# A change to a kernel

A Trainium2 kernel in Tile for eight cores. Each change is traced through the code before it is run; then its result is given, and at the end why.

## The inputs

From the reference program:

~~~python
D_MODEL = 1024
BATCH = 1
SEQ = 128
DEPTH = 1
DEC_BATCH = 1
DEC_SEQ = 512
PAST_LEN = 128
GRID_W = 64
FFT_GROUPS = 4
FFT_GC = 128
FFT_W = FFT_GROUPS * FFT_GC
SGU_GROUPS = 4
SGU_GC = 128
SGU_W = SGU_GROUPS * SGU_GC
SGU_CHUNK = 128
GLA_H = 4
GLA_DK = 128
GLA_DV = 256
GLA_LR = 16
GLA_GATE_NORM = 16.0
GLA_CHUNK = 64
D_FF = 2816
N_BRANCH = 3
N_ADA = 6
LN_EPS = 1e-5
SPLITS = [FFT_W, SGU_W, SGU_W, GLA_H * GLA_DK, GLA_H * GLA_DK, GLA_H * GLA_DV, GLA_H * GLA_DV, 2 * GLA_LR, N_BRANCH * D_MODEL]
D_IN = sum(SPLITS)
kernel_name = "hybrid_fourier_sgu_gla_diffusion_step"
_first_inputs = setup_float32
_narrow_inputs = setup_float32
~~~

The reference program's inputs, by name, type and shape, before any split over the cores:

~~~text
x_prompt: bfloat16 [1, 128, 1024]
x_sample: bfloat16 [1, 512, 1024]
state_gla: bfloat16 [1, 1, 2, 4, 128, 256]
c: bfloat16 [1, 1024]
c_ctx: bfloat16 [1024]
w_in: bfloat16 [1, 1024, 7712]
b_merge: bfloat16 [1, 3, 1024]
w_fft_out: bfloat16 [1, 512, 1024]
sgu_g: bfloat16 [1, 512]
sgu_ws: bfloat16 [1, 4, 128, 128]
sgu_b: bfloat16 [1, 4, 128]
w_sgu_out: bfloat16 [1, 512, 1024]
gla_w2: bfloat16 [1, 2, 16, 512]
gla_b: bfloat16 [1, 2, 512]
gla_norm_g: bfloat16 [1, 256]
w_gla_out: bfloat16 [1, 1024, 1024]
w_o: bfloat16 [1, 1024, 1024]
ln1_g: bfloat16 [1, 1024]
ln1_b: bfloat16 [1, 1024]
w_ada: bfloat16 [1, 1024, 6144]
b_ada: bfloat16 [1, 6144]
w_up: bfloat16 [1, 1024, 5632]
w_dw: bfloat16 [1, 3, 3, 2816]
b_dw: bfloat16 [1, 2816]
w_down: bfloat16 [1, 2816, 1024]
ln2_g: bfloat16 [1, 1024]
ln2_b: bfloat16 [1, 1024]
~~~

## The kernel

This version passes the check below. Parts that the changes do not touch are left out, as marked.

~~~python
import numpy as np
import concourse.bass as bass
from concourse import mybir
from concourse.libnrt import PhysicalAddress, get_dma_mask_from_physical, logical_to_physical_core_id
ALL = ("core_a", "core_b", "hbm")
PAIR = ("core_a", "core_b")
G8 = [list(range(8))]
BF = mybir.dt.bfloat16
F32 = mybir.dt.float32
A = mybir.AluOpType
ACT = mybir.ActivationFunctionType
EPS = 1e-5
ALPHA = 2.0 ** 0.25
I32 = mybir.dt.int32
def input_shard_spec():
    return {
        "x_prompt": (None, ALL, None),
        "x_sample": (None, ALL, None),
        "c": (None, ALL),
        "c_ctx": (ALL,),
        "w_ada": (None, ALL, None),
        "sgu_ws": (None, PAIR, None, None),
        "sgu_b": (None, PAIR, None),
        "sgu_g": (None, ALL),
        "gla_w2": (None, None, None, PAIR),
        "gla_b": (None, None, PAIR),
        "gla_norm_g": (None, "hbm"),
        "state_gla": (None, None, None, PAIR, None, "hbm"),
        "b_merge": (None, None, ALL),
        "w_dw": (None, None, None, ALL),
        "b_dw": (None, ALL),
        "w_down": (None, ALL, None),
    }
def _consts(b16):
    m = np.arange(128)[:, None]
    l = np.arange(128)[None, :]
    same = (m // 64) == (l // 64)
    mf = (same & (m <= l)).astype(np.float32)
    mb = (same & (m >= l)).astype(np.float32)
    cc = np.zeros((128, 8, 128), np.float32)
    cc[:, 0] = np.eye(128)
    cc[:, 1] = mf / 16.0
    cc[:, 2] = mb / 16.0
    cc[:, 3] = mf
    cc[:, 4] = mb
    cc[0, 5] = 1.0
    hi = np.float32(b16(ALPHA))
    cc[:, 6] = np.eye(128) * hi
    cc[:, 7] = np.eye(128) * (ALPHA - hi)
    c = np.arange(128)
    ang = 2 * np.pi * np.outer(c, c) / 128
    cs = np.zeros((2, 128, 128), np.float32)
    for s in range(2):
        cs[s, :, 0:64] = np.cos(ang)[:, 64 * s:64 * s + 64] / np.sqrt(128)
        cs[s, :, 64:128] = np.sin(ang)[:, 64 * s:64 * s + 64] / np.sqrt(128)
    t = np.arange(512)
    a5 = 2 * np.pi * (np.outer(t, t) % 512) / 512
    dft = np.zeros((128, 2, 4, 512), np.float32)
    dft[:, 0] = (np.cos(a5) / np.sqrt(512)).reshape(4, 128, 512).transpose(1, 0, 2)
    dft[:, 1] = (-np.sin(a5) / np.sqrt(512)).reshape(4, 128, 512).transpose(1, 0, 2)
    dfp = np.zeros((128, 2, 128), np.float32)
    dfp[:, 0] = np.cos(ang) / np.sqrt(128)
    dfp[:, 1] = -np.sin(ang) / np.sqrt(128)
    rsel = np.zeros((128, 5, 80), np.float32)
    for r in range(8):
        for j in range(16):
            for i in range(5):
                rsel[16 * r + j, i, 16 * i + j] = 1.0
    oh = np.zeros((16, 16, 128), np.float32)
    for k in range(16):
        oh[k, k, :] = 1.0
    return cc, cs, dft, dfp, rsel, oh
def kernel(tc, ins, outs):
    nc = tc.nc
    import ml_dtypes
    b16 = ml_dtypes.bfloat16
    last = {}
    def pin(r):
        prev = last.get(r.ins.engine)
        if prev is not None:
            tc.add_manual_dep(
                r.ins, prev, mybir.DependencyInfo(mybir.DependencyClass.NoSync, mybir.DependencyReason.DATA), reason="program order")
        last[r.ins.engine] = r.ins.name
        return r
    class Ordered:
        def __init__(self, eng):
            self.eng = eng
        def __getattr__(self, name):
            f = getattr(self.eng, name)
            def call(*a, **k):
                return pin(f(*a, **k))
            return call
    v_, s_, g_, t_ = [Ordered(e) for e in (nc.vector, nc.scalar, nc.gpsimd, nc.tensor)]
    cc_np, cs_np, dft_np, dfp_np, rsel_np, oh_np = _consts(b16)
    cc_d = nc.inline_tensor(cc_np.astype(b16), name="c_misc")
    cs_d = nc.inline_tensor(cs_np.astype(b16), name="c_cs")
# ... lines 97 to 104 left out
    with tc.sbuf_pool(name="sb", bufs=1) as sb, tc.psum_pool(name="ps", bufs=1) as ps:
        share = dict(
            xnr="R10b", xT0="ocs", xn0="R2f", ocr="R10b", yr="R10b", hT="R10c", part="R10c",
            w_uas="ada2", w_ugs0="w_vv", w_ugs1="S0", h2pr="R2h", rmr1="R8a", dft="R8a", dg="R8a", afr="R5c", h2r0="R5c", ubr="R5d", h2r1="R5d",
            eP0="E0", gel0="E0", eP1="E1", gel1="E1", eN0="E2", gel2="E2", eN1="E3", act0="E3", qT="E4", act1="E4", kT="E5", act2="E5", sm0="sm0", tr="E8", nrm="nrm", ors="E8", rc="E9", mT="E9", fT="E6", afs="E6", o2="E7", ubs="E7",
            w_g0="R2h", w_os0="R2h", w_g1="R2i", w_os1="R2i", w_r="R2j", gb10="R2j", w_f="R2k", gb11="R2k",
            ada1="R4a", ap_="R4a",
# ... lines 112 to 115 left out
        def T(shape, dt, name):
            return sb.tile(shape, dt, name=name, tag=share.get(name, name))
        def big(name):
            return ps.tile([128, 1024], F32, tag="big", bufs=2, name=name)
        def sm(name, dt=F32):
            return ps.tile([128, 512] if dt == F32 else [128, 1024], dt, tag="sm", bufs=4, name=name)
        def act(out, in_, func, **k):
            return s_.activation(out, in_, func, **k)
        flight = []
        def ld(dst, src, after=None, limit=3.0):
            r = pin(nc.sync.dma_start(out=dst, in_=src))
            n = dst.dtype_size() if hasattr(dst, "dtype_size") else 2
            row = dst.shape[-1] * n
            tot = n
            for e in dst.shape:
                tot *= e
            est = tot / (330.0 if row >= 512 else 180.0) / 1000.0
            dep, ahead = None, 0.0
            for prev, e in reversed(flight):
                if ahead >= limit:
                    dep = prev
                    break
                ahead += e
            for d in (dep, after):
                if d is not None:
                    tc.add_manual_dep(
                        r.ins, d.ins.name,
                        mybir.DependencyInfo(mybir.DependencyClass.Sync, mybir.DependencyReason.DATA), reason="load order")
            flight.append((r, est))
            return r
        def wcols(dst, w, col, n, k0=0, k1=8, **k):
            ld(dst, w[0, 128 * k0:128 * k1, bass.ds(col, n)].rearrange("(k p) c -> p k c", p=128), **k)
        eps_t = T([128, 1], F32, "eps_t")
        v_.memset(eps_t[:], EPS)
# ... lines 150 to 156 left out
        xo = T([80, 1024], BF, "xo")
        def first(eng, dst, src):
            pin(eng.dma_start(out=dst, in_=src))
        first(nc.sync, xo[0:64, :], xs[0, :, :])
        first(nc.scalar, xo[64:80, :], xp[0, :, :])
# ... lines 162 to 178 left out
        CT = (128, 128, 96)
        one_t = T([128, 1], BF, "one_t")
        v_.memset(one_t[:], 1.0)
        def rsqrt_act(dst, var):
            act(dst, var, ACT.Abs_reciprocal_sqrt, bias=eps_t[0:var.shape[0], :])
        def rsqrt_pool(dst, src, pre=1.0):
            v_.tensor_scalar(dst, src, pre, EPS, A.mult, A.add)
            g_.tensor_tensor(dst, dst, mhalf[0:dst.shape[0], 0:dst.shape[1]], A.pow)
        def wide(name, use_big=False):
            if use_big:
                return [(big(name), 0, 640)]
            return [(sm(name + "a"), 0, 512), (sm(name + "b"), 512, 640)]
        def part_of(p, a, b):
            for t, c0, c1 in p:
                if c0 <= a and b <= c1:
                    return t[:, a - c0:b - c0]
            raise AssertionError
        def each(p, f):
            for t, c0, c1 in p:
                f(t[:, 0:c1 - c0], slice(c0, c1))
        def send(col, d, s, sem, **kw):
            inc = col.remote_dma_broadcast_einops(d, s, remote_sem=sem, **kw)
            pin(col.last_trigger)
            return inc
        def exchange(pairs, stream=None, **kw):
            with tc.collective(replica_groups=G8, shared_outs=[d for d, _ in pairs], sems=len(pairs), stream=stream) as col:
                for (d, s), sem in zip(pairs, col.sems):
                    inc = send(col, d, s, sem, **kw)
                    col.wait_inc(sem, inc, acquire=[d])
        def moments(t, name):
            st = T([80, 2, 6], F32, "st_" + name)
            mv = T([80, 2], F32, "mv_" + name)
            for h in range(2):
                v_.bn_stats(st[:, h, :], t[h])
            v_.bn_aggr(mv[:], st[:].rearrange("p a b -> p (a b)"))
            return mv
# ... lines 215 to 219 left out
        csl = T([128, 2], BF, "csl")
        v_.tensor_scalar(ce[:], ce[:], 0.5, 0.5, A.mult, A.add)
        v_.tensor_mul(csl[:], ce[:], cT[:])
        bT = T([128, 48], F32, "bT")
        def mods_mm(adat, nq, name):
            pm = sm("pm_" + name)
            for q in range(nq):
                t_.matmul(pm[:, 2 * q:2 * q + 2], lhsT=adat[:, 128 * q:128 * q + 128], rhs=csl[:], start=True, stop=True)
            mo = T([128, nq, 2], F32, "mo_" + name)
            v_.tensor_copy(mo[:], pm[:, 0:2 * nq].rearrange("p (q c) -> p q c", c=2))
            rmr = T([128, 8, nq, 2], F32, "rmr" + name)
            return mo, rmr
        def mods_sum(rmr, nq, boff, name):
            red = T([128, nq, 2], F32, "rd" + name)
            v_.tensor_reduce(red[:], rmr[:].rearrange("p r q c -> p q c r"), mybir.AxisListType.X, A.add)
            v_.tensor_tensor(red[:], red[:], bT[:, boff:boff + nq].unsqueeze(2).to_broadcast([128, nq, 2]), A.add)
            return red
        xn0 = T([80, 1024], BF, "xn0")
        for h in range(2):
            sl = slice(512 * h, 512 * h + 512)
            v_.tensor_scalar(xn0[:, sl], xo[:, sl], mv0[:, 0:1], rs0[:], A.subtract, A.mult)
        mo1, rmr1 = mods_mm(ada1, 16, "1")
        exchange([(rmr1[:], mo1[:])], repeat="R p q c -> S p R q c")
        act(xo[:], xo[:], ACT.Copy, scale=ALPHA)
        xT0 = T([128, 2, 4, 80], BF, "xT0")
        xnr = T([128, 2, 8, 4, 80], BF, "xnr")
        pt0 = []
        for h in range(2):
            pt0.append(sm("pt0", BF))
            for k in range(4):
                t_.transpose(pt0[h][:, 80 * k:80 * k + 80], xn0[:, 512 * h + 128 * k:512 * h + 128 * k + 128], ident[0:80, 0:80])
        v_.tensor_copy(xT0[:, 0], pt0[0][:, 0:320].rearrange("p (k t) -> p k t", k=4))
        x_sent = act(xT0[:, 1], pt0[1][:, 0:320].rearrange("p (k t) -> p k t", k=4), ACT.Copy)
        exchange([(xnr[:, h], xT0[:, h]) for h in range(2)], "o", repeat="R p k f -> S p R k f")
        pt = sm("pt", BF)
        t_.transpose(pt[:, 0:48], brow[:], ident[0:48, 0:48])
        v_.tensor_copy(bT[:], pt[:, 0:48])
        v_.tensor_scalar_add(bT[:, 8:16], bT[:, 8:16], 1.0)
        w_k = T([128, 8, 128], BF, "w_k")
        wcols(w_k[:], w_in, pair * 128 + 2048, 128, after=x_sent)
        ld(cst[:, 1:8, :], cc_d[:, 1:8, :])
        ld(w2t[64:80, 0:128], ins["gla_w2"][0, 0, :, :])
        ld(w2t[80:96, 128:256], ins["gla_w2"][0, 1, :, :])
        ld(w2t[96:97, :], ins["gla_b"][0, :, :].rearrange("(o d) k -> o (d k)", o=1))
        ld(vrow[0:3, :], ins["b_merge"][0, :, :])
        ld(vrow[3:4, :], ins["gla_norm_g"][:, :])
        w_vv = T([128, 8, 192], BF, "w_vv")
        wcols(w_vv[:, :, 64:192], w_in, pid * 128 + 2560, 128)
        wcols(w_vv[:, :, 0:64], w_in, pid * 64 + 1024, 64)
        w_q = T([128, 8, 128], BF, "w_q")
        wcols(w_q[:], w_in, pair * 128 + 1536, 128)
        s0 = T([128, 2, 128], BF, "s0")
        ld(s0[:], ins["state_gla"][0, 0, :, 0, :, :].rearrange("d k v -> k d v"))
        w_r = T([128, 8, 128], BF, "w_r")
        wcols(w_r[:], w_in, pid * 128 + 3584, 128)
        w_f = T([128, 8, 128], BF, "w_f")
        wcols(w_f[:], w_in, pair * 128, 128)
        cst2 = T([128, 128], BF, "cst2")
        ld(cst2[:], cs_d[bass.ds(half, 1), :, :].rearrange("o p c -> (o p) c"))
        wsg = T([128, 128], BF, "wsg")
        ld(wsg[:], ins["sgu_ws"][0, 0, :, :])
        sgb = T([1, 128], BF, "sgb")
        ld(sgb[:], ins["sgu_b"][0, :, :])
        sgg = T([128, 64], BF, "sgg")
        ld(sgg[:], ins["sgu_g"][0:1, :].to_broadcast([128, 64]))
        dfp = T([128, 2, 128], BF, "dfp")
        ld(dfp[:], dfp_d[:, :, :])
        w_g = [T([128, 8, 128], BF, "w_g%d" % n) for n in range(3)]
        wcols(w_g[0][:], w_in, pid * 128 + 4640, 128)
        wdr = T([10, 352], BF, "wdr")
        ld(wdr[0:9, :], ins["w_dw"][0, :, :, :].rearrange("a b c -> (a b) c"))
        ld(wdr[9:10, :], ins["b_dw"][:, :])
        dft = T([128, 2, 4, 512], BF, "dft")
        ld(dft[:, 0], dft_d[:, 0, :, :])
        ld(dft[:, 1], dft_d[:, 1, :, :])
        ada2 = T([128, 4096], BF, "ada2")
        for h in range(2):
            ld(ada2[:, 2048 * h:2048 * h + 2048], w_ada[0, :, 2048 * h + 2048:2048 * h + 4096])
        for n in (1, 2):
            wcols(w_g[n][:], w_in, pid * 128 + 4640 + 1024 * n, 128)
        oh = T([16, 16, 128], BF, "oh")
        ld(oh[:], oh_d[:, :, :])
        w_o = T([128, 1024], BF, "w_o")
        ld(w_o[:], ins["w_o"][0, bass.ds(pid * 128, 128), :])
        w_fo = T([128, 4, 128], BF, "w_fo")
        w_so = T([128, 4, 128], BF, "w_so")
        w_go = T([128, 8, 128], BF, "w_go")
        for nm, t, j in (("w_sgu_out", w_so, 4), ("w_fft_out", w_fo, 4), ("w_gla_out", w_go, 8)):
            ld(t[:], ins[nm][0, :, bass.ds(pid * 128, 128)].rearrange("(p j) c -> p j c", j=j))
        rsel = T([128, 5, 80], BF, "rsel")
        ld(rsel[:], rsel_d[:, :, :])
        hT = T([128, 8, 640], BF, "hT")
        rm1 = mods_sum(rmr1, 16, 0, "1")
        sc1 = rm1[:, 8:16, :]
        def pmm(p, w, n, k0, k1):
            for k in range(k0, k1):
                for a, b in ((0, 512), (512, 640)):
                    t_.matmul(part_of(p, a, b)[0:n, :], lhsT=w[:, k, :], rhs=hT[:, k, a:b], start=(k == 0), stop=(k == 7))
        def proj(name, w, n=128, use_big=False):
            p = wide(name, use_big)
            pmm(p, w, n, 0, 8)
            return p
        def busy(n, rhs=None):
            pw_ = sm("pw_")
            for _ in range(n):
                t_.matmul(pw_[:, 0:512], lhsT=ident, rhs=cst[:, 0:4, :].rearrange("p a b -> p (a b)") if rhs is None else rhs, start=True, stop=True)
        busy(7, ada1[:, 0:512])
        p_u = wide("p_u", True)
        p_k = wide("p_k", True)
        for k in range(8):
            for f0, n, t0 in ((0, 64, 0), (512, 16, 64)):
                d = hT[:, k, f0:f0 + 8 * n].rearrange("p (r t) -> p r t", r=8)
                x = xnr[:, k // 4, :, k % 4, t0:t0 + n]
                if f0 == 0:
                    v_.tensor_scalar(d, x, sc1[:, k, 0:1], rm1[:, k, 0:1], A.mult, A.add)
                else:
                    act(d, x, ACT.Identity, scale=sc1[:, k, 1:2], bias=rm1[:, k, 1:2])
            pmm(p_u, w_ulr, 96, k, k + 1)
# ... lines 338 to 344 left out
        vv = vvg[:, :, 64:192]
        def vproj(b, mid=None):
            p_v = sm("p_v%d" % b)
            n = 2 if b < 2 else 1
            for i in range(2 * b, 2 * b + n):
                for k in range(8):
                    t_.matmul(p_v[:, 192 * (i % 2):192 * (i % 2) + 192], lhsT=hT[:, k, 128 * i:128 * i + 128], rhs=w_vv[:, k, :], start=(k == 0), stop=(k == 7))
                if mid is not None and i == 2 * b:
                    mid()
            v_.tensor_copy(vvg[:, 2 * b:2 * b + n, :], p_v[:, 0:192 * n].rearrange("p (t f) -> p t f", f=192))
        sp = T([128, 5, 256], BF, "sp")
        pz = big("pz")
        pz4 = sm("pz4")
        for i in range(5):
            o = pz[:, 256 * i:256 * i + 256] if i < 4 else pz4[:, 0:256]
            t_.matmul(o, lhsT=ul[64:97, 128 * i:128 * i + 128], rhs=w2t[64:97, :], start=True, stop=True)
        pmm(p_k, w_k, 128, 3, 8)
# ... lines 362 to 366 left out
        for d in range(2):
            pG.append(big("pG%d" % d))
            for i in range(5):
                t_.matmul(pG[d][:, 128 * i:128 * i + 128], lhsT=sp[:, i, 128 * d:128 * d + 128], rhs=cst[:, 1 + d, :], start=True, stop=True)
            eN.append(T([128, 640], BF, "eN%d" % d))
            eP.append(T([128, 640], BF, "eP%d" % d))
            dec.append(T([128, 10], F32, "dc%d" % d))
            kg.append(T([128, 640], BF, "kg%d" % d))
            act(eN[d][:], pG[d][:, 0:640], ACT.Exp)
        for d in range(2):
            act(eP[d][:], pG[d][:, 0:640], ACT.Exp, scale=-1.0)
            act(dec[d][:], pG[d][:, 0:640].rearrange("p (c l) -> p c l", l=64)[:, :, 63 if d == 0 else 0], ACT.Exp, scale=-1.0)
        for d in range(2):
            v_.tensor_mul(kg[d][:], kT[:], eN[d][:])
        kgt = []
        def ktrans(d):
            pk = sm("pkt", BF)
            for i in range(5):
                t_.transpose(pk[:, 128 * i:128 * i + 128], kg[d][:, 128 * i:128 * i + 128], ident)
            kt_ = T([128, 5, 128], BF, "kgt%d" % d)
            v_.tensor_copy(kt_[:], pk[:, 0:640].rearrange("p (i c) -> p i c", i=5))
            kgt.append(kt_)
        vproj(0)
        ktrans(0)
        vproj(1, lambda: ktrans(1))
        p_q = wide("p_q")
        pmm(p_q, w_q, 128, 0, 1)
        vg = T([128, 5, 64], F32, "vg")
        uT = T([64, 640], BF, "uT")
        act(vg[:], vvg[:, :, 0:64], ACT.Gelu_apprx_tanh)
        qT = T([128, 640], BF, "qT")
        qg, am = [], []
        def qgate(d):
            qg.append(T([128, 640], BF, "qg%d" % d))
            v_.tensor_mul(qg[d][:], qT[:], eP[d][:])
        S = [T([128, 10, 128], BF, "S%d" % d) for d in range(2)]
        W = [T([128, 10, 128], F32, "W%d" % d) for d in range(2)]
        fin = T([128, 2, 128], BF, "fin")
        pU = []
        pUp = [sm("pUp8"), sm("pUp9")]
        for d in range(2):
            pU.append(big("pU%d" % d))
        for cs in ((8, 9, 0, 1, 2, 3), (4, 5, 6, 7)):
            for d in range(2):
                for c in cs:
                    i, b = c // 2, 64 * (c % 2)
                    o = 512 * (c % 2) + 128 * (c // 2)
                    dst = pU[d][:, o:o + 128] if c < 8 else pUp[c - 8][:, 128 * d:128 * d + 128]
                    t_.matmul(dst, lhsT=kgt[d][b:b + 64, i, :], rhs=vv[b:b + 64, i, :], start=True, stop=True)
        pmm(p_q, w_q, 128, 1, 8)
        each(p_q, lambda p, sl: act(qT[:, sl], p, ACT.Copy, scale=128.0 ** -0.5))
        for d in range(2):
            a, b = (8, 9) if d == 0 else (9, 8)
            ua, ub = pUp[a - 8][:, 128 * d:128 * d + 128], pUp[b - 8][:, 128 * d:128 * d + 128]
            v_.tensor_copy(W[d][:, a, :], ua)
            v_.scalar_tensor_tensor(W[d][:, b, :], W[d][:, a, :], dec[d][:, a:a + 1], ub, A.mult, A.add)
        def state(d, c, pc):
            if d == 0:
                act(S[d][:, c, :], W[d][:, pc, :], ACT.Copy, scale=dec[d][:, pc:pc + 1])
            else:
                g_.tensor_scalar(S[d][:, c, :], W[d][:, pc, :], dec[d][:, pc:pc + 1], 0.0, A.mult, A.add)
        def scan(n):
            for d in range(2):
                c = n if d == 0 else 7 - n
                o = 512 * (c % 2) + 128 * (c // 2)
                u = pU[d][:, o:o + 128]
                if n == 0:
                    v_.tensor_tensor(W[d][:, c, :], u, s0[:, d, :], A.add)
                else:
                    pc = c - 1 if d == 0 else c + 1
                    state(d, c, pc)
                    v_.scalar_tensor_tensor(W[d][:, c, :], W[d][:, pc, :], dec[d][:, pc:pc + 1], u, A.mult, A.add)
        def intra(d):
            pA = wide("pA%d" % d)
            for i in range(5):
                sl = slice(128 * i, 128 * i + 128)
                t_.matmul(part_of(pA, 128 * i, 128 * i + 128), lhsT=kg[d][:, sl], rhs=qg[d][:, sl], start=True, stop=True)
            return pA
        def mask(d, pA):
            a_ = T([128, 640], BF, "am%d" % d)
            each(pA, lambda p, sl: v_.tensor_tensor(
                a_[:, sl].rearrange("p (i c) -> p i c", c=128), p.rearrange("p (i c) -> p i c", c=128),
                cst[:, 3 + d, :].unsqueeze(1).to_broadcast([128, (sl.stop - sl.start) // 128, 128]), A.mult))
            am.append(a_)
        tg = []
        def gate(n, p_g=None, k0=0):
            p_g = wide("p_g%d" % n) if p_g is None else p_g
            pmm(p_g, w_g[n], 128, k0, 8)
            t = T([128, 640], BF, "tg%d" % n)
            each(p_g, lambda p, sl: act(t[:, sl], p, ACT.Tanh, scale=0.5, bias=vecT[:, n:n + 1]))
            tg.append(t)
        for n in range(3):
            scan(n)
        for d in range(2):
            qgate(d)
        p_f = proj("p_f", w_f)
        fT = T([128, 640], BF, "fT")
        each(p_f, lambda p, sl: act(fT[:, sl], p, ACT.Copy))
        pA0 = intra(0)
        scan(3)
        mask(0, pA0)
        p_r = proj("p_r", w_r)
        pA1 = intra(1)
        scan(4)
        tr = T([128, 640], BF, "tr")
        rc = T([128, 640], BF, "rc")
        rg = T([128, 640], F32, "rg")
        for n in range(5, 8):
            scan(n)
        mask(1, pA1)
        for d in range(2):
            state(d, 9 if d == 0 else 8, 8 if d == 0 else 9)
        vst = T([128, 5, 6], F32, "vst")
        for i in range(5):
            v_.bn_stats(vst[:, i, :], vg[:, i, :])
        vsr = T([128, 8, 5, 6], F32, "vsr")
        exchange([(vsr[:], vst[:])], "v", repeat="R p a b -> S p R a b")
        for p, c0, c1 in p_r:
            act(tr[:, c0:c1], p[:, 0:c1 - c0], ACT.Tanh, scale=0.5)
            act(rc[:, c0:c1], p[:, 0:c1 - c0], ACT.Copy)
        vecT = T([128, 4], F32, "vecT")
        wsT = T([128, 128], BF, "wsT")
        wdT = T([128, 3, 10], F32, "wdT")
        pw = sm("pw", BF)
        t_.transpose(pw[:, 0:128], wsg[:], ident)
        for ct in range(3):
            t_.transpose(pw[0:CT[ct], 128 + 16 * ct:128 + 16 * ct + 10], wdr[:, 128 * ct:128 * ct + CT[ct]], ident[0:10, 0:10])
        t_.transpose(pw[:, 192:196], vrow[:], ident[0:4, 0:4])
        v_.tensor_scalar_mul(vecT[:], pw[:, 192:196], 0.5)
        mo2, rmr2 = mods_mm(ada2, 32, "2")
        exchange([(rmr2[:], mo2[:])], repeat="R p q c -> S p R q c")
        v_.scalar_tensor_tensor(rg[:], tr[:], 1.0, rc[:], A.add, A.mult)
        p_p = wide("p_p")
        for i in range(5):
            t_.matmul(part_of(p_p, 128 * i, 128 * i + 128), lhsT=fT[:, 128 * i:128 * i + 128], rhs=cst2[:], start=True, stop=True)
        fp = T([128, 5, 128], BF, "fp")
        each(p_p, lambda p, sl: act(fp[:, sl.start // 128:sl.stop // 128, :], p.rearrange("p (i c) -> p i c", c=128), ACT.Copy))
        act(wsT[:], pw[:, 0:128], ACT.Copy)
        for ct in range(3):
            act(wdT[0:CT[ct], ct, :], pw[0:CT[ct], 128 + 16 * ct:128 + 16 * ct + 10], ACT.Copy)
        p_o = big("p_o")
        for i in range(5):
            sl = slice(128 * i, 128 * i + 128)
            mm = [(vv[:, i, :], am[0][:, sl], sl), (vv[:, i, :], am[1][:, sl], sl)]
            for c in (2 * i, 2 * i + 1):
                cl = slice(64 * c, 64 * c + 64)
                for d in range(2):
                    first = (c == (0 if d == 0 else 7)) if c < 8 else (c == (8 if d == 0 else 9))
                    if first and c >= 8:
                        continue
                    lt = s0[:, d, :] if first else S[d][:, c, :]
                    mm.append((lt, qg[d][:, cl], cl))
            for n, (lt, rh, osl) in enumerate(mm):
                t_.matmul(p_o[:, osl], lhsT=lt, rhs=rh, start=(n == 0), stop=(n == len(mm) - 1), skip_group_check=True)
        ocs = T([128, 640], BF, "ocs")
        CUT = ((0, 384), (384, 640))
        for c0, c1 in CUT:
            v_.scalar_tensor_tensor(ocs[:, c0:c1], p_o[:, c0:c1], vecT[:, 3:4], rg[:, c0:c1], A.mult, A.mult)
        o2 = T([128, 640], BF, "o2")
        act(o2[:], p_o[:, 0:640], ACT.Square)
        ocr = T([128, 8, 640], BF, "ocr")
        exchange([(ocr[:, :, c0:c1], ocs[:, c0:c1]) for c0, c1 in CUT], "o", repeat="R (p m) f -> S (R p) m f", sizes=dict(m=8))
        p_a = wide("p_a")
        for i in range(4):
            for e in range(2):
                t_.matmul(part_of(p_a, 0, 512)[0:64], lhsT=fp[:, i, 64 * e:64 * e + 64], rhs=dft[:, e, i, :], start=(i == 0 and e == 0), stop=(i == 3 and e == 1))
        for e in range(2):
            t_.matmul(part_of(p_a, 512, 640)[0:64], lhsT=fp[:, 4, 64 * e:64 * e + 64], rhs=dfp[:, e, :], start=(e == 0), stop=(e == 1))
        p_s = sm("p_s")
        for i in range(5):
            t_.matmul(p_s[:, i:i + 1], lhsT=o2[:, 128 * i:128 * i + 128], rhs=one_t[:], start=True, stop=True)
        vmv = T([128, 5, 2], F32, "vmv")
        vs2 = T([128, 5, 8, 6], F32, "vs2")
        v_.tensor_copy(vs2[:], vsr[:].rearrange("p r a b -> p a r b"))
        for i in range(5):
            v_.bn_aggr(vmv[:, i, :], vs2[:, i].rearrange("p a b -> p (a b)"))
        vrs = T([128, 5], F32, "vrs")
        rsqrt_pool(vrs[:], vmv[:, :, 1])
        afs = T([64, 640], BF, "afs")
        each(p_a, lambda p, sl: act(afs[:, sl], p[0:64], ACT.Copy))
        sss = T([128, 5], F32, "sss")
        v_.tensor_copy(sss[:], p_s[:, 0:5])
        ssr = T([128, 8, 5], F32, "ssr")
        exchange([(ssr[:], sss[:])], "s", repeat="R p f -> S p R f")
        afr = T([128, 4, 640], BF, "afr")
        exchange([(afr[:], afs[:])], "a", repeat="R (p m) f -> S (R p) m f", sizes=dict(m=4))
        def rowgate(n, c, gr):
            pb = big("pb%d%d" % (n, c))
            for k in range(8):
                t_.matmul(pb[:, 128 * k:128 * k + 128], lhsT=oh[:, 8 * c + k, :], rhs=gr[:], start=True, stop=True)
            return pb
        def rowgate_c(n, off):
            gc = T([128, 2, 8], BF, "gc%d" % n)
            v_.tensor_copy(gc[:], rm2[:, off:off + 8, :].rearrange("p k c -> p c k"))
            return gc
        def rowgate_t(gcs):
            pg = sm("pgT", BF)
            for n, gc in enumerate(gcs):
                t_.transpose(pg[0:16, 128 * n:128 * n + 128], gc[:].rearrange("p c k -> p (c k)"), ident)
            return [pg[0:16, 128 * n:128 * n + 128] for n in range(len(gcs))]
        def rowgate_r(n, pg, mul):
            gr = T([16, 128], BF, "gr%d" % n)
            v_.tensor_scalar_mul(gr[:], pg, mul)
            return gr
        rm2 = mods_sum(rmr2, 32, 16, "2")
        gc1, gc2 = rowgate_c(0, 0), rowgate_c(1, 24)
        for i in range(5):
            v_.tensor_scalar(vg[:, i, :], vg[:, i, :], vmv[:, i, 0:1], vrs[:, i:i + 1], A.subtract, A.mult)
        gate(0)
        act(uT[:], ul[0:64, :], ACT.Gelu_apprx_tanh)
        vn = T([128, 5, 64], BF, "vn")
        v_.tensor_tensor(vn[:], vg[:], sgg[:].unsqueeze(1).to_broadcast([128, 5, 64]), A.mult)
        pg1, pg2 = rowgate_t([gc1, gc2])
        gr1, gr2 = rowgate_r(0, pg1, 0.5), rowgate_r(1, pg2, 1.0)
        p_m = big("p_m")
        for i in range(5):
            sl = slice(128 * i, 128 * i + 128)
# ... lines 584 to 590 left out
        ss4 = ssr[:].rearrange("p (h s) i -> p h s i", s=2)
        v_.tensor_tensor(s4[:], ss4[:, :, 0, :], ss4[:, :, 1, :], A.add)
        rsqrt_pool(rst[:].rearrange("p h i -> p (h i)"), s4[:].rearrange("p h i -> p (h i)"), 1.0 / 256)
        ubs = T([64, 640], BF, "ubs")
# ... lines 595 to 601 left out
        for d in range(2):
            b = 9 if d == 0 else 8
            g_.tensor_scalar(fin[:, d, :], W[d][:, b, :], dec[d][:, b:b + 1], 0.0, A.mult, A.add)
        lnv = {}
        for nm in ("ln1_g", "ln1_b", "ln2_g", "ln2_b"):
# ... lines 607 to 616 left out
        def yout(name, w, src, nk, cuts, use_big=False):
            p = wide(name, use_big)
            for a, b in cuts:
                for j in range(nk):
                    t_.matmul(part_of(p, a, b), lhsT=w[:, j, :], rhs=src[:, j, a:b], start=(j == 0), stop=(j == nk - 1))
            return p
        def owned(f, t, a, b):
            if a >= 512:
                f(t[:, a:b], slice(a, b), lambda x: x)
            else:
                f(t[:, 0:512].rearrange("p (i s j) -> p s i j", i=4, s=8)[:, a // 64:b // 64], slice(a, b), lambda x: x.rearrange("p (s i j) -> p s i j", i=4, j=16))
        m1 = T([128, 640], BF, "m1")
        m2 = T([128, 640], BF, "m2")
# ... lines 630 to 637 left out
        def out_rows(c):
            v_.tensor_mul(w_os[c][:], w_o[:], rowgate(0, c, gr1)[:, :])
        out_rows(0)
        p_g = wide("p_g2")
        pmm(p_g, w_g[2], 128, 0, 4)
        p_b = big("p_b")
        for i in range(5):
            t_.matmul(p_b[:, 128 * i:128 * i + 128], lhsT=rsb[:, i, :], rhs=ident, start=True, stop=True)
        ors = T([128, 640], BF, "ors")
        act(ors[:], p_b[:, 0:640], ACT.Copy)
        def rescale(n):
            c0, c1 = CUT[n]
            for eng, m0, m1_ in ((g_, 6, 8), (v_, 0, 6)):
                o = ocr[:, m0:m1_, c0:c1]
                eng.tensor_tensor(o, o, ors[:, c0:c1].unsqueeze(1).to_broadcast([128, m1_ - m0, c1 - c0]), A.mult)
# ... lines 653 to 658 left out
        def scaled(g, k):
            return w_ugs[k // 4][:, k % 4, :] if g else w_uas[:, k, :]
        for k in range(8):
            act(scaled(0, k), w_ua[:, k, :], ACT.Copy, scale=sc2[:, k, 0:1])
        ya = yout("ya", w_fo, afr, 4, ((0, 512), (512, 640)))
        each(ya, lambda p, sl: v_.scalar_tensor_tensor(m1[:, sl], tg[0][:, sl], 1.0, p, A.add, A.mult))
        yb = yout("yb", w_so, ubr, 4, ((0, 512), (512, 640)))
        each(yb, lambda p, sl: v_.scalar_tensor_tensor(m2[:, sl], tg[1][:, sl], 1.0, p, A.add, A.mult))
        v_.tensor_tensor(m1[:], m1[:], m2[:], A.add)
        def base(p, x):
            for h in range(2):
                t_.matmul(p[h][0:80, :], lhsT=ident[0:80, 0:80], rhs=x[:, 512 * h:512 * h + 512], start=True, stop=False)
            return p
        for a, b in ((0, 384), (384, 512), (512, 640)):
            yc = (big if a == 0 else sm)("yc%d" % a)
            for j in range(8):
                t_.matmul(yc[:, 0:b - a], lhsT=w_go[:, j, :], rhs=ocr[:, j, a:b], start=(j == 0), stop=(j == 7))
            v_.scalar_tensor_tensor(m3[:, a:b], tg[2][:, a:b], 1.0, yc[:, 0:b - a], A.add, A.mult)
            owned(lambda d, sl, o: v_.tensor_tensor(d, o(m3[:, sl]), o(m1[:, sl]), A.add), mT, a, b)
            if a == 384:
                p_x = base([sm("p_x0"), sm("p_x1")], xo)
        x1s = T([80, 1024], BF, "xs1")
        pds = {}
        def start(nm, g, hs, new, partial):
            for h in hs:
                t = new("pd_%s%d%d" % (nm, g[0], h))
                for n, i in enumerate(g):
                    pds[i, h] = t[:, 512 * n:512 * n + 512]
            for h in hs:
                for i in g:
                    partial(pds[i, h], i, h, 0)
        def rscatter(nm, stream, p, steps, partial, middle, gates=None):
            part = T([128, 5, 1024], BF, "part")
            rsv = T([128, 5, 1024], BF, "rsv")
            with tc.collective(replica_groups=G8, shared_outs=[rsv[:]], sems=5, stream=stream) as col:
                for g, hs, new in steps:
# ... lines 695 to 700 left out
                    for i in g:
                        if gates is None:
                            v_.tensor_copy(part[:, i, 0:512], pds[i, 0])
                        else:
                            v_.tensor_tensor(part[:, i, 0:512], pds[i, 0], gates[i // 4][:, 0:512], A.mult)
                        act(part[:, i, 512:1024], pds[i, 1], ACT.Copy)
                        inc = send(col, rsv[:, i, :], part[:, i, :], col.sems[i], rearrange="R (S j) n -> S (R j) n", sizes=dict(j=16))
                        col.wait_inc(col.sems[i], inc, acquire=[rsv[:, i, :]])
# ... lines 709 to 714 left out
        def partial1(p, i, h, part):
            if part == 0:
                t_.matmul(p, lhsT=mT[:, 128 * i:128 * i + 128], rhs=w_os[i // 4][:, 512 * h:512 * h + 512], start=True, stop=True)
        yr = T([128, 5, 1024], BF, "yr")
        def middle1(p):
            for k in range(8):
                v_.tensor_scalar_mul(scaled(1, k), w_ug[:, k, :], sc2[:, k, 0:1])
            for i in range(2):
                v_.memset(yr[:, i, :], 0.0)
            busy(3)
            return p
        def clear(a, b):
            for i in range(a, b):
                act(yr[:, i, :], cst[:].rearrange("p a b -> p (a b)"), ACT.Copy, scale=0.0)
        B2 = (0, 1)
        p_x = rscatter("p_x", "r", p_x, (
            ((0,), B2, sm), ((1, 2), B2, big), ((0,), B2, None), ((3,), B2, sm), ((1, 2), B2, None),
            ((4,), B2, big), ((3,), B2, None), ((4,), B2, None)), partial1, middle1)
        PT = ((1, 3, 4, 5), (), ())
        GT = ((0,), (0, 1), (0, 1, 2, 3))
        dg = T([128, 3, 9, 128], BF, "dg")
        for ct in range(3):
            n = CT[ct]
            for tp in sorted({3, 4, 5, *PT[ct]}):
                g_.tensor_scalar(dg[0:n, ct, tp, 0:n], ident[0:n, 0:n], wdT[0:n, ct, tp:tp + 1], 0.0, A.mult, A.add)
        ap_ = T([128, 3, 10, 66], BF, "ap_")
        pp_ = T([128, 3, 130], BF, "pp_")
        g_.memset(ap_[:], 0.0)
        g_.memset(pp_[:], 0.0)
        class Affine:
            def __init__(self, p, gname, bname, name, out):
                self.p, self.g, self.b, self.name, self.out = p, lnv[gname], lnv[bname], name, out
                self.mv = moments(p, name)
                self.nrm = T([80, 1024], BF, "nrm")
                self.nm = T([80, 1], F32, "nm_" + name)
                self.rs = T([80, 1], F32, "rs_" + name)
                self.nb = T([80, 1], F32, "nb_" + name)
                rsqrt_act(self.rs[:], self.mv[:, 1:2])
            def neg(self):
                v_.tensor_scalar_mul(self.nm[:], self.mv[:, 0:1], -1.0)
                act(self.nb[:], self.nm[:], ACT.Copy, scale=self.rs[:])
                act(self.nrm[:, 512:1024], self.p[1], ACT.Identity, scale=self.rs[:], bias=self.nb[:])
            def one(self, c, n):
                sl = slice(c, c + n)
                v_.scalar_tensor_tensor(self.nrm[:, sl], self.p[0][:, sl], self.mv[:, 0:1], self.g[:, sl], A.subtract, A.mult)
            def two(self, c, n):
                sl = slice(c, c + n)
                v_.scalar_tensor_tensor(self.out[:, sl], self.nrm[:, sl], self.rs[:], self.b[:, sl], A.mult, A.add)
            def mul(self, c, n):
                sl = slice(c, c + n)
                v_.tensor_tensor(self.nrm[:, sl], self.nrm[:, sl], self.g[:, sl], A.mult)
            def add(self, c, n):
                sl = slice(c, c + n)
                v_.tensor_tensor(self.out[:, sl], self.nrm[:, sl], self.b[:, sl], A.add)
        x1 = T([80, 1024], BF, "x1")
        f1 = Affine(p_x, "ln1_g", "ln1_b", "a", x1)
# ... lines 771 to 775 left out
        v_.bn_stats(st2[:, 0, :], x1[:, 0:512])
        f1.add(512, 512)
        v_.bn_stats(st2[:, 1, :], x1[:, 512:1024])
        mv2 = T([80, 2], F32, "mv_b")
# ... lines 780 to 782 left out
        for c in range(2):
            gb2.append(T([128, 1024], BF, "gb1%d" % c))
            act(gb2[c][:], rowgate(1, c, gr2)[:, :], ACT.Copy)
        p_h = sm("p_h")
        for ct in range(3):
            for g, w in enumerate((w_ua, w_ug)):
# ... lines 789 to 793 left out
        shift = T([128, 6], F32, "shift")
        act(shift[:, 0:4], p_h[:, 0:4], ACT.Copy)
        act(shift[0:96, 4:6], p_h[0:96, 4:6], ACT.Copy)
        rsqrt_act(rs2[:], mv2[:, 1:2])
        w_ds = T([128, 2, 3, 512], BF, "w_ds")
        def gated(c, q):
            g_.tensor_tensor(w_ds[0:CT[q], c, q, :], w_dn[0:CT[q], q, 512:1024], gb2[c][0:CT[q], 512:1024], A.mult)
# ... lines 801 to 803 left out
        for h in range(2):
            sl = slice(512 * h, 512 * h + 512)
            v_.tensor_scalar(xn2[:, sl], x1[:, sl], mv2[:, 0:1], rs2[:], A.subtract, A.mult)
        h2 = [T([128, 4, 64], BF, "h2%d" % h) for h in range(2)]
        h2r = [T([128, 8, 4, 64], BF, "h2r%d" % h) for h in range(2)]
# ... lines 809 to 811 left out
        with tc.collective(replica_groups=G8, shared_outs=[h2r[0][:], h2r[1][:], h2pr[:]], sems=3) as col:
            pv = []
            for h in range(2):
                pt2 = sm("pt2", BF)
                for k in range(4):
                    t_.transpose(pt2[:, 80 * k:80 * k + 80], xn2[:, 512 * h + 128 * k:512 * h + 128 * k + 128], ident[0:80, 0:80])
                pv.append(pt2[:, 0:320].rearrange("p (k t) -> p k t", k=4))
            v_.tensor_copy(h2[0][:], pv[0][:, :, 0:64])
            act(h2[1][:], pv[1][:, :, 0:64], ACT.Copy)
            act(x1s[:], x1[:], ACT.Copy, scale=ALPHA)
            act(warm[:], eps_t[:], ACT.Gelu_apprx_tanh)
            clear(2, 4)
            for h in range(2):
                v_.tensor_tensor(
                    thp[:, 4 * h:4 * h + 4, :], pv[h][:, :, 64:80], sc2[:, 4 * h:4 * h + 4, 1].unsqueeze(2).to_broadcast([128, 4, 16]), A.mult)
            v_.tensor_tensor(h2p[:], thp[:], rm2[:, 8:16, 1].unsqueeze(2).to_broadcast([128, 8, 16]), A.add)
            for sem, d, x in zip(col.sems, (h2r[0], h2r[1], h2pr), (h2[0], h2[1], h2p)):
                inc = send(col, d[:], x[:], sem, repeat="R p k f -> S p R k f")
                col.wait_inc(sem, inc, acquire=[d[:]])
            tc.hold_ready_signals(G8, col.last_trigger.ins, stream="s")
        def up(p, g, ct, k0, k1):
            n = CT[ct]
            for k in range(k0, k1):
                r = h2r[k // 4][:, :, k % 4, :]
                if g:
                    r = r.rearrange("p s (i j) -> p i s j", i=4)
                t_.matmul(
                    part_of(p, 0, 512)[0:n, :], lhsT=scaled(g, k)[:, 128 * ct:128 * ct + n], rhs=r,
                    start=(k == 0), stop=(k == 7))
        def upp(p, g, ct):
            n = CT[ct]
            for k in range(8):
                t_.matmul(
                    part_of(p, 512, 640)[0:n, :], lhsT=(w_ua, w_ug)[g][:, k, 128 * ct:128 * ct + n], rhs=h2pr[:, :, k, :],
                    start=(k == 0), stop=(k == 7))
        fir = T([128, 2, 8, 128], BF, "fir")
# ... lines 848 to 857 left out
        def padded(ct):
            n = CT[ct]
            act(ap_[0:n, ct, 1:9, 1:65], part_of(p_ua[ct], 0, 512)[0:n].rearrange("p (r c) -> p r c", r=8), ACT.Identity, bias=shift[0:n, 2 * ct:2 * ct + 1])
            pool_taps(ct, 0, 1 + (ct > 0))
        def padded_prompt(ct):
            n = CT[ct]
            act(pp_[0:n, ct, 1:129], part_of(p_ua[ct], 512, 640)[0:n], ACT.Copy)
        def shifted(ct, tp):
            dy, dx = tp // 3, tp % 3
            return ap_[0:CT[ct], ct, dy:dy + 8, dx:dx + 64]
        pacc = T([128, 2, 512], F32, "pacc")
        def rows8(t, ct):
            return t[0:CT[ct], ct % 2, :].rearrange("p (r c) -> p r c", r=8)
        ptmp = [T([128, 512], F32, "ptmp%d" % q) for q in range(2)]
        def pool_taps(ct, q0, q1):
            n = CT[ct]
            acc = rows8(pacc if ct else cacc, ct)
            for q in range(q0, q1):
                tp = GT[ct][q]
                d = ptmp[q % 2][0:n, :].rearrange("p (r c) -> p r c", r=8) if q else acc
                act(d, shifted(ct, tp), ACT.Copy, scale=wdT[0:n, ct, tp:tp + 1])
                if q:
                    g_.tensor_tensor(acc, acc, d, A.add)
        def taps(ct, between={}):
            todo = [tp for tp in range(9) if tp not in PT[ct] + GT[ct]]
            acc = rows8(cacc, ct)
            for q, tp in enumerate(todo):
                w = wdT[0:CT[ct], ct, tp:tp + 1]
                d = rows8(accb, ct) if q == len(todo) - 1 and PT[ct] else acc
                v_.scalar_tensor_tensor(d, shifted(ct, tp), w, rows8(pacc, ct) if q == 0 and ct else acc, A.mult, A.add)
                if q in between:
                    between[q]()
# ... lines 890 to 892 left out
        def gelu(ct, x):
            act(gel[ct][0:CT[ct], 0:512].rearrange("p (i s j) -> p s i j", i=4, s=8),
                x.rearrange("p (s i j) -> p s i j", s=8, i=4), ACT.Gelu_apprx_tanh, bias=wdT[0:CT[ct], ct, 9:10])
        def glu(ct):
            n = CT[ct]
            v_.scalar_tensor_tensor(
                actv[ct][0:n, 0:512], part_of(p_ug[ct], 0, 512)[0:n], shift[0:n, 2 * ct + 1:2 * ct + 2], gel[ct][0:n, 0:512], A.add, A.mult)
        def glu_prompt(ct):
            n = CT[ct]
            v_.tensor_tensor(actv[ct][0:n, 512:640], gel[ct][0:n, 512:640], part_of(p_ug[ct], 512, 640)[0:n], A.mult)
# ... lines 903 to 953 left out
        def partial2(p, i, h, part):
            for ct in ((0, 1), (2,))[part]:
                n = CT[ct]
                t_.matmul(p, lhsT=actv[ct][0:n, 128 * i:128 * i + 128], rhs=w_ds[0:n, i // 4, ct, :] if h else w_dn[0:n, ct, 0:512], start=(ct == 0), stop=(ct == 2))
# ... lines 958 to 992 left out
~~~

## The check

Each version is built for the chip and then run in the instruction-level simulator with its race detector on. The run must end, and the outputs must be finite and agree with the reference within bounds. A version can fail by a data race, a semaphore race, a deadlock, NaN or inf, wrong values, a read of memory that it has not written, or a refusal by the build. The simulator fills memory that was never written with NaN and refuses most reads of bytes that still belong to an earlier tile. Tile gives a tile its slot at its first write; tiles of one tag take their slots in the order in which the code first writes them, while other ready work may be reordered; a deadlock over slots is found when the kernel is built.

## Change 1, to the kernel above

~~~diff
--- before.py
+++ after.py
@@ -55,9 +55,9 @@
         cs[s, :, 64:128] = np.sin(ang)[:, 64 * s:64 * s + 64] / np.sqrt(128)
     t = np.arange(512)
     a5 = 2 * np.pi * (np.outer(t, t) % 512) / 512
-    dft = np.zeros((128, 2, 4, 512), np.float32)
-    dft[:, 0] = (np.cos(a5) / np.sqrt(512)).reshape(4, 128, 512).transpose(1, 0, 2)
-    dft[:, 1] = (-np.sin(a5) / np.sqrt(512)).reshape(4, 128, 512).transpose(1, 0, 2)
+    dft = np.zeros((128, 2, 4, 257), np.float32)
+    dft[:, 0] = (np.cos(a5) / np.sqrt(512)).reshape(4, 128, 512).transpose(1, 0, 2)[:, :, 0:257]
+    dft[:, 1] = (-np.sin(a5) / np.sqrt(512)).reshape(4, 128, 512).transpose(1, 0, 2)[:, :, 0:257]
     dfp = np.zeros((128, 2, 128), np.float32)
     dfp[:, 0] = np.cos(ang) / np.sqrt(128)
     dfp[:, 1] = -np.sin(ang) / np.sqrt(128)
@@ -289,7 +289,7 @@
         wdr = T([10, 352], BF, "wdr")
         ld(wdr[0:9, :], ins["w_dw"][0, :, :, :].rearrange("a b c -> (a b) c"))
         ld(wdr[9:10, :], ins["b_dw"][:, :])
-        dft = T([128, 2, 4, 512], BF, "dft")
+        dft = T([128, 2, 4, 257], BF, "dft")
         ld(dft[:, 0], dft_d[:, 0, :, :])
         ld(dft[:, 1], dft_d[:, 1, :, :])
         ada2 = T([128, 4096], BF, "ada2")
@@ -403,7 +403,7 @@
         W = [T([128, 10, 128], F32, "W%d" % d) for d in range(2)]
         fin = T([128, 2, 128], BF, "fin")
         pU = []
-        pUp = [sm("pUp8"), sm("pUp9")]
+        pUp = sm("pUp")
         for d in range(2):
             pU.append(big("pU%d" % d))
         for cs in ((8, 9, 0, 1, 2, 3), (4, 5, 6, 7)):
@@ -411,13 +411,13 @@
                 for c in cs:
                     i, b = c // 2, 64 * (c % 2)
                     o = 512 * (c % 2) + 128 * (c // 2)
-                    dst = pU[d][:, o:o + 128] if c < 8 else pUp[c - 8][:, 128 * d:128 * d + 128]
+                    dst = pU[d][:, o:o + 128] if c < 8 else pUp[:, 256 * d + 128 * (c - 8):256 * d + 128 * (c - 8) + 128]
                     t_.matmul(dst, lhsT=kgt[d][b:b + 64, i, :], rhs=vv[b:b + 64, i, :], start=True, stop=True)
         pmm(p_q, w_q, 128, 1, 8)
         each(p_q, lambda p, sl: act(qT[:, sl], p, ACT.Copy, scale=128.0 ** -0.5))
         for d in range(2):
             a, b = (8, 9) if d == 0 else (9, 8)
-            ua, ub = pUp[a - 8][:, 128 * d:128 * d + 128], pUp[b - 8][:, 128 * d:128 * d + 128]
+            ua, ub = [pUp[:, 256 * d + 128 * (c - 8):256 * d + 128 * (c - 8) + 128] for c in (a, b)]
             v_.tensor_copy(W[d][:, a, :], ua)
             v_.scalar_tensor_tensor(W[d][:, b, :], W[d][:, a, :], dec[d][:, a:a + 1], ub, A.mult, A.add)
         def state(d, c, pc):
@@ -487,7 +487,7 @@
         vecT = T([128, 4], F32, "vecT")
         wsT = T([128, 128], BF, "wsT")
         wdT = T([128, 3, 10], F32, "wdT")
-        pw = sm("pw", BF)
+        pw = ps.tile([128, 2048], BF, tag="big", bufs=2, name="pw")
         t_.transpose(pw[:, 0:128], wsg[:], ident)
         for ct in range(3):
             t_.transpose(pw[0:CT[ct], 128 + 16 * ct:128 + 16 * ct + 10], wdr[:, 128 * ct:128 * ct + CT[ct]], ident[0:10, 0:10])
@@ -526,12 +526,13 @@
         act(o2[:], p_o[:, 0:640], ACT.Square)
         ocr = T([128, 8, 640], BF, "ocr")
         exchange([(ocr[:, :, c0:c1], ocs[:, c0:c1]) for c0, c1 in CUT], "o", repeat="R (p m) f -> S (R p) m f", sizes=dict(m=8))
-        p_a = wide("p_a")
-        for i in range(4):
-            for e in range(2):
-                t_.matmul(part_of(p_a, 0, 512)[0:64], lhsT=fp[:, i, 64 * e:64 * e + 64], rhs=dft[:, e, i, :], start=(i == 0 and e == 0), stop=(i == 3 and e == 1))
+        p_e = [sm("p_e%d" % e) for e in range(2)]
         for e in range(2):
-            t_.matmul(part_of(p_a, 512, 640)[0:64], lhsT=fp[:, 4, 64 * e:64 * e + 64], rhs=dfp[:, e, :], start=(e == 0), stop=(e == 1))
+            for i in range(4):
+                t_.matmul(p_e[e][0:64, 0:257], lhsT=fp[:, i, 64 * e:64 * e + 64], rhs=dft[:, e, i, :], start=(i == 0), stop=(i == 3))
+        p_a = sm("p_a")
+        for e in range(2):
+            t_.matmul(p_a[0:64, 0:128], lhsT=fp[:, 4, 64 * e:64 * e + 64], rhs=dfp[:, e, :], start=(e == 0), stop=(e == 1))
         p_s = sm("p_s")
         for i in range(5):
             t_.matmul(p_s[:, i:i + 1], lhsT=o2[:, 128 * i:128 * i + 128], rhs=one_t[:], start=True, stop=True)
@@ -543,7 +544,11 @@
         vrs = T([128, 5], F32, "vrs")
         rsqrt_pool(vrs[:], vmv[:, :, 1])
         afs = T([64, 640], BF, "afs")
-        each(p_a, lambda p, sl: act(afs[:, sl], p[0:64], ACT.Copy))
+        osn = T([64, 257], F32, "osn")
+        act(osn[:], p_e[1][0:64, 0:257], ACT.Copy)
+        act(afs[:, 512:640], p_a[0:64, 0:128], ACT.Copy)
+        v_.tensor_tensor(afs[:, 0:257], p_e[0][0:64, 0:257], osn[:], A.add)
+        v_.tensor_tensor(afs[:, 511:256:-1], p_e[0][0:64, 1:256], osn[:, 1:256], A.subtract)
         sss = T([128, 5], F32, "sss")
         v_.tensor_copy(sss[:], p_s[:, 0:5])
         ssr = T([128, 8, 5], F32, "ssr")
~~~

### Trace

1. The diff, in order.
- `_consts`: `dft` keeps columns 0..256 of 512, cosine and minus sine.
- `dft` tile and its two loads: `[128, 2, 4, 257]` BF, tag `R8a`.
- `pUp`: two `sm` tiles become one `[128, 512]` F32 tile; writes and reads go to column `256*d + 128*(c-8)`.
- `pw`: moves from tag `sm` to tag `big`, `[128, 2048]` BF.
- `p_a`: split into `p_e[0]`, `p_e[1]` (257 columns each) and `p_a` (128 columns), all `sm`.
- `afs`: four writes, one with slice `511:256:-1`; new F32 tile `osn`.

2. Is the half spectrum enough? The old sum was `E[k] + O[k]`, with E from cosine and O from minus sine. With t an integer, cos at 512-k equals cos at k and sin changes sign, so output 512-k is `E[k] - O[k]`. The reversed slice starts at 511 and ends at 257: 255 elements. The sources `1:256` also have 255. k=1 goes to 511, k=255 to 257. Columns 0..256 come from the addition and 512..639 from `p_a`. All 640 columns of `afs` are written before the exchange, so the values hold.

3. Are the new operands legal? `v_.tensor_tensor(afs[:, 0:257], p_e[0][0:64, 0:257], osn[:], A.add)` has one PSUM input and one in SBUF; the Trainium skill allows VectorE one tensor input from PSUM. All start at partition 0. The output is bf16 in SBUF at step -1, offset 1022 bytes, element-aligned. An access pattern may hold a negative step as far as the Trainium skill describes (it lists ±1 for the packed mode). Whether the slice syntax builds is a small residual risk. `osn` is written by ACT just before its two reads, under its own name.

4. Sizes. `dft` per partition falls from 8192 to 2·4·257·2 = 4112 bytes. `dg` in tag `R8a` takes 3·9·128·2 = 6912, `rmr1` 1024. On the printed sharers the tag shrinks by 1280, and `osn` adds 1028, so there is no visible growth. The matmul's moving operand starts at multiples of 514 bytes, even, so aligned for bf16. `dft_d` is made on lines left out; the loads take all its columns.

5. Tag `big`, 2 slots of 4096 bytes: can `pw` block? Its size is 2048·2 = 4096, equal to the others. Order: `pU0`, `pU1`, `pw`, `p_o`, `p_m`. `pw` needs `pU0` released, whose last reader is `scan(7)`, d=0. The scans need only matmuls written before `pw`, and `mask(1, pA1)` follows `intra(1)`, also before it. `p_o` takes the other slot after `scan(7)`, d=1. `p_m` waits for `vecT`, `wsT` and `wdT`, all earlier in code than `p_o`'s matmuls. No cycle.

6. Tag `sm`, 4 slots. At the update stage `p_qa`, `p_qb` and `pUp` are live: three. `p_f` takes the free slot and the next one freed; `pA0`, `p_r` and `pA1` follow on released slots, `pUp` being read by the two `W` lines before any scan. Later `p_e0`, `p_e1`, `p_a`, `p_s` fill all four. `gate(0)` then needs a slot; the readers (`osn`, `afs`, `sss`) all stand before it in ACT and DVE order and need only earlier matmuls and the `vsr` exchange. No cycle.

7. Accumulation bits. `p_e[0]` and `p_e[1]` are separate tiles, each with its own group of i = 0..3, so one group's start does not clear the other's bits. In `pUp` each of four matmuls is `start=True, stop=True` on its own 128 columns: clearing bits leaves data, and nothing accumulates. That closes for the bits alone.

8. Does the merged `pUp` keep writers apart? The matmul is `lhsT=kgt[d][b:b + 64, i, :]` with `b = 64 * (c % 2)`. First trips, d=0: c=8 gives i=4, b=0, contraction rows 0..63, output columns 0..127. c=9 gives i=4, b=64, rows 64..127, columns 128..255. Then c=0 (rows 0..63, `pU0` column 0) and c=1 (rows 64..127, column 512, the next bank). For d=1: c=8 to columns 256..383, c=9 to 384..511. The last trip, c=7 in d=1, goes to column 512 + 384 of `pU1`, its second bank.

9. So in `pU` every even chunk writes the first bank and every odd chunk the second: 512 F32 columns are exactly 2 KiB. Before the change `pUp[c - 8]` did likewise, one tile per row half. Now c=8 and c=9 write one bank, partitions 0..127, all four quadrants, from row tiles (0..63) and (64..127).

10. Does TensorE order close it? The Trainium skill says of PSUM that different row tiles cannot access one bank at the same time, that software must synchronize them, and that two such writes in one bank and quadrant raise `PSUM_COLLISION`. On TensorE it says matmuls in distinct row groups run concurrently, starting about 4 ns apart; completion in program order does not stop the overlap. Disjoint columns do not help, since the bank is the unit.

11. Is there a wait between them? c=8 and c=9 are adjacent in the loop and read the same `kgt[d]` and `vv`, both ready before c=8; nothing from another engine lies between. Within one tile two TensorE instructions get queue order only, which is enough except across row tiles. Two adjacent pairs (d=0, d=1) are exposed. The finding stands: unordered accesses to one PSUM bank.

12. Other row tiles in the change. In `pw` the transposes contract over 128, 10 and 4 rows, all from partition 0, so the rows overlap and none is a separate tile. The `p_e` and `p_a` matmuls contract all 128 rows. These close.

13. Weighing: the spectrum split, slots, sizes and operands hold on the printed lines, with the reversed slice as a small build risk. The merged `pUp` puts row tiles 0 and 64 into one bank back to back on every schedule, as PE order is pinned. The forecast is a PSUM bank conflict at c=8 against c=9, reported as a data race.

Verdict before the run: it fails with a data race (chance of passing: 10 in 100).

### Result

The version failed with a data race.

~~~text
concourse.bass_interp.WorkerRaceCondition: Worker process crashed during simulation: 1 (exit code 1), 2 (exit code 1), 3 (exit code 1), 4 (exit code 1), 5 (exit code 1), 6 (exit code 1), 7 (exit code 1), 8 (exit code 1)
Worker 1 raised bass_rust.PsumBankConflict: PSUM bank conflict (core 0): PE WRITE(pUp_434) and the earlier PE WRITE(pUp_434) both use PSUM bank 1, partitions 0-31, and nothing orders them: the earlier instruction is PE instruction #264 and engine PE is only synchronized with PE instructions through #242. PSUM collision: two Tensor Engine matmuls from different row tiles (stationary operands at SBUF partitions 0 and 64, tiling mode 64x128) write the same PSUM bank quadrant (partitions 0-127 and 0-127) without ordering. The PE array runs different row tiles of one tiling mode concurrently; on tr [cut]
Prior Instruction I-437 :  PE Matmult wait:S[DVE_88]>=33 out=[dt.float32@pUp_434_set:[[512, 128], [1, 128]]] in=[dt.bfloat16@vvg_309_set+832:[[960, 64], [1, 128]], dt.bfloat16@kgt0_393_set+512:[[640, 64], [1, 128]]] start_tensor_calc=True stop_tensor_calc=True tile_size=(64, 128) tile_position=(0, 0) ldweights=False  layer=timed_kernel
Current Instruction I-438 :  PE Matmult out=[dt.float32@pUp_434_set+128:[[512, 128], [1, 128]]] in=[dt.bfloat16@vvg_309_set+62272:[[960, 64], [1, 128]], dt.bfloat16@kgt0_393_set+41472:[[640, 64], [1, 128]]] start_tensor_calc=True stop_tensor_calc=True tile_size=(64, 128) tile_position=(64, 0) ldweights=False  layer=timed_kernel
Prior Instruction Traceback:
File "kernel.py", line 415, in kernel
t_.matmul(dst, lhsT=kgt[d][b:b + 64, i, :], rhs=vv[b:b + 64, i, :], start=True, stop=True)
File "kernel.py", line 91, in call
return pin(f(*a, **k))
~~~

## Trying a fix

Steps 8 to 11 found it: I-437 and I-438 are c=8 and c=9 at d=0, with stationary partitions 0 and 64, both in `pUp`, bank 1. The merge set it off; with no wait or explicit drain between them, c=8 and c=9 need separate banks, and `pU` has no spare columns, so two tiles return.

~~~diff
--- before.py
+++ after.py
@@ -404,5 +404,5 @@
         fin = T([128, 2, 128], BF, "fin")
         pU = []
-        pUp = sm("pUp")
+        pUp = [sm("pUp8"), sm("pUp9")]
         for d in range(2):
             pU.append(big("pU%d" % d))
@@ -412,5 +412,5 @@
                     i, b = c // 2, 64 * (c % 2)
                     o = 512 * (c % 2) + 128 * (c // 2)
-                    dst = pU[d][:, o:o + 128] if c < 8 else pUp[:, 256 * d + 128 * (c - 8):256 * d + 128 * (c - 8) + 128]
+                    dst = pU[d][:, o:o + 128] if c < 8 else pUp[c - 8][:, 128 * d:128 * d + 128]
                     t_.matmul(dst, lhsT=kgt[d][b:b + 64, i, :], rhs=vv[b:b + 64, i, :], start=True, stop=True)
         pmm(p_q, w_q, 128, 1, 8)
@@ -418,5 +418,5 @@
         for d in range(2):
             a, b = (8, 9) if d == 0 else (9, 8)
-            ua, ub = [pUp[:, 256 * d + 128 * (c - 8):256 * d + 128 * (c - 8) + 128] for c in (a, b)]
+            ua, ub = pUp[a - 8][:, 128 * d:128 * d + 128], pUp[b - 8][:, 128 * d:128 * d + 128]
             v_.tensor_copy(W[d][:, a, :], ua)
             v_.scalar_tensor_tensor(W[d][:, b, :], W[d][:, a, :], dec[d][:, a:a + 1], ub, A.mult, A.add)
~~~

Every even chunk now writes another bank than every odd one. `p_qa`, `p_qb`, `pUp8` and `pUp9` fill the four `sm` slots, as in the passing kernel, and `p_f` takes those freed first. The half spectrum and `pw` in `big` stay. The crash came before the simulator reached them, so the reversed write of `afs` and the four `sm` tiles around `p_e` are the remaining risk; both hold on the printed lines. Chance of passing: 88 in 100.

The patched version passed the check.

The pass confirms that separate banks for the two row halves cure the fault, with no added order. It gives up one part of the change, the single `pUp`, and with it the saved `sm` slot; the half spectrum and `pw` in `big` stay. The other printed matmuls show no second place to mend. The patched version was not run on a chip.

## Why change 1 failed

The deciding rule is the Trainium skill's on PSUM: different row tiles of one tiling mode may run at once and must not write the same bank and quadrant unordered; disjoint columns do not help. Before the change, `pUp[c - 8]` gave each row half its own tile, and so its own bank.

A run on the chip would be hit too: the skill reports error 1004 for such writes at four or more columns, and these have 128.

The trace in hindsight. Steps 8 to 11 decided it. The run stopped at the d=0 pair, so the d=1 pair was not reached.

Step 1 is false in "`afs`: four writes": there are three, `512:640`, `0:257` and `511:256:-1`; the fourth new instruction writes `osn`.

The simulator started, so the build accepted `511:256:-1`. The patched version keeps the half spectrum, the reversed slice and `pw` under tag `big`, so its pass bears out steps 2, 3 and 5 for the check. Step 4 leans on left-out lines for other sharers of `R8a` and for `dft_d`. Step 6 counts slots for the single `pUp`; with two tiles all four `sm` slots are taken there, and the pass shows that this still fits.

To carry over. When two PSUM tiles are merged into one bank, work out the starting SBUF partition of each matmul's operands: writers from different row tiles of one tiling mode whose outputs share a 32-partition quadrant need separate banks or a real wait or an explicit drain, even at disjoint columns.
